# A change to a kernel

A Trainium2 kernel in raw Bass. Each change is traced through the code before it is run; then its result is given, and at the end why.

## The inputs

From the reference program:

~~~python
D_MODEL = 1024
BATCH = 1
SEQ = 512
DEPTH = 1
GRID_W = 64
CTX_LEN = 256
MIX_WIDTH = D_MODEL // 2
HEAD_DIM = 64
GQA_HEADS = MIX_WIDTH // HEAD_DIM
GQA_KV_HEADS = GQA_HEADS // 4
NA_HEADS = MIX_WIDTH // HEAD_DIM
NA_WIN_ROWS = 8
NA_WIN_COLS = 16
FOURIER_WIDTH = MIX_WIDTH
FOURIER_GROUPS = 4
FOURIER_GROUP_DIM = FOURIER_WIDTH // FOURIER_GROUPS
CONV_WIDTH = MIX_WIDTH
CONV_KERNEL = 31
N_BRANCHES = 4
N_EXPERTS = 16
N_EXPERT_GROUPS = 4
EXPERTS_PER_GROUP = N_EXPERTS // N_EXPERT_GROUPS
TOP_K = 2
EXPERT_FF = D_MODEL // 2
Q_BLOCK = 128
ROPE_THETA = 10000.0
EPS = 1e-6
ATTN_SCALE = HEAD_DIM ** -0.5
GQA_Q_WIDTH = GQA_HEADS * HEAD_DIM
GQA_KV_WIDTH = GQA_KV_HEADS * HEAD_DIM
NA_WIDTH = NA_HEADS * HEAD_DIM
PROJ_SIZES = (GQA_Q_WIDTH, GQA_KV_WIDTH, GQA_KV_WIDTH, NA_WIDTH, NA_WIDTH, NA_WIDTH,
              FOURIER_WIDTH, 2 * CONV_WIDTH, N_BRANCHES * D_MODEL)
PROJ_SPLITS = tuple(int(v) for v in np.cumsum(PROJ_SIZES)[:-1])
DEPTH_2 = 2
RET_HEADS = 4
def setup_inputs(seed=0):
    out = dict(first_inputs(seed))
    for name, value in second_inputs(seed + 1).items():
        if name != "x":
            out[name + "_2"] = value
    return out
def setup_inputs(seed=0):
    import zlib
    import numpy as np
    out = dict(_drawn_inputs(seed))
    spreads = {}
    factors = {'norm1_g': 3.274,
     'q_norm_g': 8.0,
     'k_norm_g': 8.0,
     'na_rpb': 8.0,
     'conv_b': 3.572,
     'conv_norm_g': 5.69,
     'attn_norm_w_2': 2.677,
     'ret_norm_w_2': 6.888,
     'dsa_kv_norm_w_2': 8.0,
     'final_norm_w_2': 2.669}
    for name, (base, spread) in spreads.items():
        noise = np.random.default_rng([zlib.crc32(name.encode()), seed]).standard_normal(out[name].shape)
        drawn = base * np.exp(spread * noise) if base else spread * noise
        out[name] = jnp.asarray(drawn.astype(out[name].dtype))
    for name, factor in factors.items():
        out[name] = (out[name] * factor).astype(out[name].dtype)
    return out
~~~

## The kernel

This version passes the check below. Parts that the changes do not touch are left out, as marked.

~~~python
from contextlib import ExitStack
import concourse.bass as bass
from concourse import mybir
import numpy as np
F32 = mybir.dt.float32
F32R = mybir.dt.float32r
I32 = mybir.dt.int32
ALU = mybir.AluOpType
ACT = mybir.ActivationFunctionType
AX = mybir.AxisListType
P = 128
D = 1024
S = 512
C = 256
HD = 64
NK = D // P
NT = S // P
NC = C // P
UN = 512
UK = UN // P
SCALE = HD ** -0.5
# ... lines 22 to 28 left out
NHEADS = 16
KEYS = S + C
NSEL = 128
TAKEN = -3.0e38
BIG_E = 1.0e30
WIN = 127
# ... lines 35 to 46 left out
    def at(self, name, k=1):
        v = self.n.get(name, 0) + k
        for i, adds in self.frames:
            if adds.get(name, 0):
                v = i * adds[name] + v
        return v
    def next(self, name, k=1):
        v = self.at(name, k)
        self.skip(name, k)
        return v
    def skip(self, name, k=1):
        self.n[name] = self.n.get(name, 0) + k
    def loop(self, count, body):
        key = (self.key, self.loops)
        self.loops += 1
        before = dict(self.n)
        with self.eng.Fori(0, count) as i:
            self.frames.append((i, self.turns.get(key, {})))
            body(i)
            self.frames.pop()
        got = {s: v - before.get(s, 0) for s, v in self.n.items() if v != before.get(s, 0)}
        self.turns[key] = got
        for s, v in got.items():
            self.n[s] += (count - 1) * v
# ... lines 71 to 90 left out
def program(nc, t, out, turns, only_first=False):
    ctx = ExitStack()
    with ctx:
        def sb(name, shape, dt=F32):
            return ctx.enter_context(nc.sbuf_tensor(name, shape, dt))
        def flat(ap):
            return ap.rearrange("p a b -> p (a b)")
        sems = Sems(nc, ctx)
        X = sb("X", [P, NT, D])
        BIG = sb("BIG", [P, NT * D])
        hH, hL = sb("hH", [P, NK, S], F32R), sb("hL", [P, NK, S], F32R)
        aH, aL = sb("aH", [P, UK, S], F32R), sb("aL", [P, UK, S], F32R)
        W = [sb(f"W{i}", [P, UK, UN]) for i in range(2)]
# ... lines 104 to 106 left out
        G = sb("G", [P, NK, S])
        Z = sb("Z", [P, 4, S + 2 * PADT])
        F = sb("F", [P, 2, 512])
        AT = sb("AT", [P, 3 * KEYS])
        QS = [sb(f"QS{i}", [P, S]) for i in range(2)]
        KS = [sb(f"KS{i}", [P, KEYS]) for i in range(2)]
        VS = [sb(f"VS{i}", [P, KEYS // P, HD]) for i in range(2)]
        ES = [sb(f"ES{i}", [P, 14, 64]) for i in range(2)]
# ... lines 115 to 120 left out
        IDN = sb("IDN", [P, P])
# ... lines 122 to 128 left out
        MX, MXC, NM, DEN, RD = (sb(n, [P, 2]) for n in ("MX", "MXC", "NM", "DEN", "RD"))
# ... lines 130 to 133 left out
        BKP = ctx.enter_context(nc.psum_tensor("BKP", [P, 2048], F32))
        BK = [BKP[:, i * 512:(i + 1) * 512] for i in range(4)]
        SC = ctx.enter_context(nc.psum_tensor("SCP", [P, 1024], F32))
        TP = ctx.enter_context(nc.psum_tensor("TPP", [P, 1024], F32))
        OB = [BK[0][:, 0:HD], BK[1][:, 0:HD]]
        OT = [BK[0][s * HD:(s + 1) * HD, :] for s in range(2)]
        SCS = [SC[:, :], BKP[:, 1024:2048]]
        qT_d = nc.dram_tensor("qT_scratch", (NHEADS, HD, S), F32).ap()
        kT_d = nc.dram_tensor("kT_scratch", (NHEADS, HD, KEYS), F32).ap()
        v_d = nc.dram_tensor("v_scratch", (NHEADS, KEYS, HD), F32).ap()
        yT_d = nc.dram_tensor("yT_scratch", (512, S), F32).ap()
        gate_d = nc.dram_tensor("gate_scratch", (4 * NK, P, S), F32).ap()
        rpb_d = nc.dram_tensor("rpb_scratch", (8 * 15, 64, WIN), F32).ap()
        xg_d = nc.dram_tensor("xg_scratch", (NTILE * SLOTS, D), F32).ap()
        y_d = nc.dram_tensor("y_scratch", (NTILE * SLOTS, D), F32).ap()
        XN = BIG[:].rearrange("p (t d) -> p t d", t=NT)
# ... lines 150 to 155 left out
        T1, T2 = G[:, 0:4, :], G[:, 4:8, :]
        U1, U2 = BV[:, 0:4, :], BV[:, 4:8, :]
        STB = [ST[0][:], ST[1][:], XN[:, :, 256:768]]
        RPR = G[:, 4:8, :]
        OBR = [TP[:, 0:HD], TP[:, 512:512 + HD]]
# ... lines 161 to 167 stand in the diff
        MW = [W[0][:], W[1][:], G[:, 4:8, :], AT[:, 0:UK * UN].rearrange("p (k n) -> p k n", k=UK)]
        GB, GF = AT[:, 0:D], AT[:, D:2 * D]
        DG = AT[:, 2048:2304]
        VR = F[0:V_ALL, 0, 0:P]
        CWR = F[0:NTAP, 1, :]
# ... lines 173 to 187 left out
        XB = flat(ES[0][:])[:, 0:S]
# ... lines 189 to 197 left out
        SEL, QI = G[:, 0:4, :], G[:, 4:8, :]
# ... lines 199 to 228 left out
        BANKS = [f"bank_free{j}" for j in range(4)]
        @block.sync
        def _(sp):
# ... lines 232 to 236 left out
                sp.wait_ge(sems["w_lo"], T.next("w_lo"))
                if paused:
                    sp.sem_inc(sems["paused"], 1)
# ... lines 240 to 243 left out
            def load(dst, src, name):
                sp.dma_start(dst, src).then_inc(sems[name], 16)
            def row(ap, n):
                return ap.rearrange("(o n) -> o n", o=1).to_broadcast([P, n])
            def pick(ap, l):
                return ap[bass.ds(l, 1)].rearrange("a k n -> (a k) n")
# ... lines 250 to 300 left out
                sp.sem_inc(sems["paused"], 1)
                gate_unit(u, col)
            def heads(count, base, nk, bias=None, before=None, gates=None):
                def qk(h, s):
                    for r in range(2):
                        load(QS[s][r * HD:(r + 1) * HD, :], pick(qT_d, h), f"qk_landed{s}")
                        load(KS[s][r * HD:(r + 1) * HD, 0:nk], pick(kT_d, h)[:, 0:nk], f"qk_landed{s}")
                def values(h, s):
                    load(VS[s][:, 0:nk // P, :], pick(v_d, h)[0:nk, :].rearrange("(t p) d -> p t d", p=P), f"head_landed{s}")
# ... lines 310 to 318 left out
                def later(i):
                    if gates is not None:
                        next_gates(0, i * 512 + (gates + 512))
                    for s in range(2):
                        sp.wait_ge(sems["head_lo"], T.next("head_lo"))
                        sp.sem_inc(sems["paused"], 1)
# ... lines 325 to 327 left out
                    for s in range(2):
                        if bias is None:
                            T.skip("head_nm", NT)
                        else:
                            sp.wait_ge(sems["head_nm"], T.next("head_nm", NT))
                            sp.sem_inc(sems["paused"], 1)
                            bias(i * 2 + (2 + s), s)
                        sp.wait_ge(sems["head_oe"], T.next("head_oe"))
                        sp.sem_inc(sems["paused"], 1)
# ... lines 337 to 343 left out
                sp.wait_ge(sems["head_oe"], T.next("head_oe", 2))
                sp.sem_inc(sems["paused"], 1)
            def retention_head(h, s):
                if h < 2:
                    for b in range(2):
                        sp.wait_ge(sems[f"st_written{b}"], T.at(f"st_written{b}", stored(STORES_2, b, "rv" if b else "rqk")))
                        sp.sem_inc(sems["paused"], 1)
                else:
                    sp.wait_ge(sems["ret_oe"], T.next("ret_oe", NT))
                sp.sem_inc(sems["paused"], 1)
                load(QS[s][0:HD, :], pick(qT_d, h), f"head_landed{s}")
                load(KS[s][0:HD, 0:S], pick(kT_d, h)[:, 0:S], f"head_landed{s}")
                load(VS[s][:, 0:NT, :], pick(v_d, h)[0:S, :].rearrange("(t p) d -> p t d", p=P), f"head_landed{s}")
                load(flat(ES[s][:])[:, 0:S], pick(t["k_decay"], h), f"head_landed{s}")
            def after_retention(s):
                if s == 0:
                    for b in range(3):
                        sp.wait_ge(sems[f"st_written{b}"], T.next(f"st_written{b}", stored(STORES_2, b)))
                        sp.sem_inc(sems["paused"], 1)
                sp.wait_ge(sems["ret_oe"], T.next("ret_oe", NT))
# ... lines 364 to 369 stand in the diff
                gate_unit(u, 3840 + 256 * u)
            heads(8, 0, KEYS, gates=3840)
            sp.wait_ge(sems["rpb_stored"], T.at("rpb_stored", 16 * 8))
            def na_bias(h, s):
                if isinstance(h, int) and h == 0:
                    sp.wait_ge(sems["xg_zeroed"], T.next("xg_zeroed", 16 * NTILE))
                for rr in range(2):
                    src = bass.AP(rpb_d.tensor, h * (15 * 64 * WIN) + ((1 - rr) * 64 * WIN + 63),
                                  [[WIN - 1, 64], [64 * WIN, 14], [1, 64]])
                    load(ES[s][rr * 64:(rr + 1) * 64, :, :], src, f"bias_landed{s}")
            heads(8, 8, KEYS, na_bias, gates=3840 + 2048)
# ... lines 381 to 407 left out
            def experts_weights():
                first = T.at("w_lo", 1)
# ... lines 410 to 418 left out
                for m, (n, p) in enumerate(UNITS):
                    own = n if p < 4 else n - 1
                    sp.wait_ge(sems["w_lo"], first + m - (0 if m < 2 else 2))
# ... lines 422 to 426 left out
                    if p < 4:
                        src = pick(t["w_expert_gu"][0], e)[p * 256:(p + 1) * 256, :]
                    else:
                        src = pick(t["w_expert_down"][0], e)[(p - 4) * 256:(p - 3) * 256, :]
# ... lines 431 to 444 left out
            def layer(l):
# ... lines 446 to 448 left out
                sp.sem_inc(sems["paused"], 1)
# ... lines 450 to 453 left out
                load(KNW, t["dsa_kv_norm_w_2"][bass.ds(l, 1), :].to_broadcast([P, P]), "lay_landed")
                load(RNW[:], t["ret_norm_w_2"].rearrange("l h d -> l (h d)")[bass.ds(l, 1), :].to_broadcast([P, 256]), "lay_landed")
                blk(w2, 1920, 72)
                blk(w2, 1024, 384)
                blk(w2, 0, paused=True)
                blk(w2, UN)
                blk(w2, 1992 + UN)
                blk(w2, 1992)
                retention_head(1, 1)
                retention_head(0, 0)
# ... lines 464 to 470 stand in the diff
                def chunk(c):
                    blk(pick(t["w_up_2"], l), c * UN)
                    for hf in range(2):
                        unit(t["w_down_2"][bass.ds(l, 1), bass.ds(c * UN, UN), hf * UN:(hf + 1) * UN]
# ... lines 475 to 480 stand in the diff
            for i in range(NT):
                sp.wait_ge(sems["out_ready"], T.next("out_ready"))
                sp.dma_start(out[0, i * P:(i + 1) * P, :], XN[:, i, :]).then_inc(sems["out_written"], 16)
            sp.wait_ge(sems["out_written"], T.next("out_written", 16 * NT))
        @block.gpsimd
        def _(pool):
# ... lines 487 to 490 left out
            for n in range(NTILE):
                pool.dma_start(xg_d[n * SLOTS:(n + 1) * SLOTS, :].rearrange("p (h d) -> p h d", h=2),
                               flat(ES[0][:])[:, 0:512].unsqueeze(1).to_broadcast([P, 2, 512])).then_inc(sems["xg_zeroed"], 16)
            def store(seq, name, dmas):
# ... lines 495 to 497 left out
                pool.sem_inc(sems["paused"], 1)
                for dst, src in dmas:
                    pool.dma_start(dst, src).then_inc(sems[f"st_written{s}"], 16)
            def qk(dst, s, b0=0, nb=4):
                return [(dst[2 * b:2 * b + 2].rearrange("h d s -> (h d) s"), STB[s][:, b0 + b, 0:dst.shape[2]])
                        for b in range(nb)]
# ... lines 504 to 559 left out
        def _(pe):
# ... lines 561 to 566 left out
                pe.wait_ge(sems["w_lo"], T.next("w_lo"))
# ... lines 568 to 688 left out
            def attend(count, loads, keys, PTB, read, beside=None):
                chunks = lambda n: range(0, keys(n % NT), 512)
                def scores(n):
                    s, tt = (n // NT) % 2, n % NT
                    if tt == 0:
                        pe.wait_ge(sems["head_lo"], T.next("head_lo"))
                    nk = keys(tt)
                    for c0 in range(0, nk, 512):
                        c1 = min(nk, c0 + 512)
                        dst = SCS[n % 2][:, c0:c1]
                        pe.matmul(dst, QX[s][:, tt * P:(tt + 1) * P], KX[s][:, c0:c1], start=True, stop=False,
                                  skip_group_check=True)
                        mm = pe.matmul(dst, QX[s][:, tt * P:(tt + 1) * P], KL[s][:, c0:c1], start=False, stop=True,
                                       skip_group_check=True)
                    mm.then_inc(sems["head_s"], 1)
                def turned(n):
                    pe.wait_ge(sems["head_pn"], T.next("head_pn"))
                    for c, c0 in enumerate(chunks(n)):
                        pe.wait_ge(sems["head_ptc"], T.next("head_ptc:free"))
                        bank = (n if len(chunks(n)) == 1 else c) % 2 * 512
                        for k0 in range(c0, min(c0 + 512, keys(n % NT)), P):
                            mm = pe.transpose(TP[:, bank + k0 - c0:bank + k0 - c0 + P], PR[n % 2][:, k0:k0 + P], IDN[:])
                        mm.then_inc(sems["head_pt"], 1)
                def values(s):
                    done = sum(len(chunks(tt)) for tt in range(NT))
                    pe.wait_ge(sems["head_ptc"], T.next("head_ptc:full", done))
                    pe.wait_ge(sems["head_oe"], T.next("head_oe"))
                    pe.wait_ge(sems[f"head_landed{s}"], T.next(f"head_landed{s}", 16 * loads))
                    nk = keys(NT - 1) // P
                    for kt in range(nk):
                        q0 = kt * P if keys(0) == P else 0
                        mm = pe.matmul(OT[s][:, q0:S], VS[s][:, kt, :], PTB[s][kt // 4][:, kt % 4, q0:S], start=kt == 0,
                                       stop=kt == nk - 1, skip_group_check=True)
                    mm.then_inc(sems["head_o"], 1)
                def body(first, last):
                    for n in range(2 * NT):
                        if n + 2 < 2 * NT or not last:
                            pe.wait_ge(sems[read], T.next(read))
                            scores(n + 2)
                        else:
                            T.skip(read)
                        if beside:
                            beside(n)
                        turned(n)
                        if n % NT == 0 and not (first and n == 0):
                            values(1 if n == 0 else 0)
                for b in BANKS:
                    pe.wait_ge(sems[b], T.at(b))
                pe.sem_inc(sems["head_o"], 2)
                T.skip("head_ptc:full", 2)
                scores(0)
                scores(1)
                body(True, False)
                pe.sem_inc(sems["paused"], 1)
                if count > 4:
                    T.loop(count // 2 - 2, lambda i: body(False, False))
                body(False, True)
                values(1)
                T.skip("head_ptc:free", 2)
                pe.wait_ge(sems["head_oe"], T.next("head_oe", 2))
# ... lines 749 to 754 stand in the diff
                unit((YH[i], YL[i]), 0, "F", UN, True, True)
                if i == 0:
                    pe.wait_ge(sems["cv_step"], 1)
                    for j in range(4):
                        mm = pe.matmul(SC[:, 0:512], ONE, CT[:, j, :], start=j == 0, stop=j == 3)
# ... lines 760 to 770 left out
            def rows_of(src, bank):
                for k in range(NK):
                    mm = pe.matmul(bank[:, k * P:(k + 1) * P], src[:, k * P:(k + 1) * P], IDN[:], start=True, stop=True,
                                   skip_group_check=True)
# ... lines 775 to 798 left out
            pe.matmul(TP[:, 64:128], M_ONE, RT(5).rearrange("p t e -> p (t e)"), start=True, stop=True,
                      skip_group_check=True).then_inc(sems["rt_pe"], 1)
            s0 = slot[0]
            def experts():
                first = T.at("w_lo", 1)
# ... lines 804 to 816 left out
                def unit_of(m, n, p):
                    pe.wait_ge(sems["w_lo"], first + m)
# ... lines 819 to 821 left out
                    k0 = 2 * p if up else 2 * (p - 4)
                    last = UK - 1 if not up else NK - 1
                    for kk in range(2):
                        for hf in range(2):
                            dst = BK[2 * (n % 2) + hf] if up else SC[:, hf * 512:(hf + 1) * 512]
                            c = slice(hf * 512, (hf + 1) * 512)
                            pe.matmul(dst, ah[:, k0 + kk, :], wh[:, kk, c], start=k0 + kk == 0, stop=False,
                                      skip_group_check=True)
                            pe.matmul(dst, ah[:, k0 + kk, :], wl[:, kk, c], start=False, stop=False, skip_group_check=True)
                            mm = pe.matmul(dst, al[:, k0 + kk, :], wh[:, kk, c], start=False, stop=k0 + kk == last,
                                           skip_group_check=True)
# ... lines 833 to 857 left out
            def layer(l):
                pe.wait_ge(sems["norm_xn"], T.next("norm_xn", NT))
                turn_direct(cols_of(XN), NK)
                at = iter([(n, 1 + n // 8, n % 8) for n in range(24)])
# ... lines 862 to 870 left out
                def indexed(u):
                    def go(j):
                        index()
                        if j == 3 and IXTURNS[u] == 5:
                            index()
# ... lines 876 to 893 left out
                def retention(u):
                    def go(j):
                        hd, part = (u * 4 + j) // 5, (u * 4 + j) % 5
                        s = hd % 2
                        if part == 0:
                            pe.wait_ge(sems[f"head_landed{s}"], T.next(f"head_landed{s}", 64))
                        if part < 2:
                            for kt in (2 * part, 2 * part + 1):
                                if part == 1:
                                    pe.wait_ge(sems["ret_d"], T.next("ret_d"))
                                pe.matmul(SC[:, (kt % 2) * 512:(kt % 2) * 512 + S - kt * P], KS[s][0:HD, kt * P:(kt + 1) * P],
                                          QS[s][0:HD, kt * P:S], start=True, stop=True,
                                          skip_group_check=True).then_inc(sems["ret_s"], 1)
# ... lines 907 to 934 left out
                unit(h, 4, "F", UN, False, True, each=retention(0))
                unit(h, 0, "F", UN, True, False, each=retention(1))
                unit(h, 4, "F", UN, False, True, each=retention(2))
                unit(h, 0, "T", UN, True, False, each=retention(3))
# ... lines 939 to 945 stand in the diff
                blk(h, "T")
                blk(h, "T")
                pe.wait_ge(sems["norm_xn"], T.next("norm_xn", NT))
                turn_direct(cols_of(XN), NK)
# ... lines 950 to 954 left out
                pe.sem_inc(sems["paused"], 1)
# ... lines 956 to 959 left out
        def _(act):
# ... lines 961 to 963 left out
            def hi():
# ... lines 965 to 968 left out
                act.activation(WH[s][:], W[s][:], ACT.Copy).then_inc(sems["w_hi"], 1)
# ... lines 970 to 982 left out
            def out(j, nj=4):
                act.wait_ge(sems["gemm_done"], T.at("gemm_done:out", (j + 1) * (4 // nj)))
            def copies(dst, cols=UN, nj=4, ready=None, each=None):
                def go():
                    for j in range(nj):
                        out(j, nj)
                        if each:
                            each(j)
                        act.activation(dst(j), BK[j][:, 0:cols], ACT.Copy).then_inc(sems[BANKS[j]], 1)
                    for j in range(nj, 4):
                        act.sem_inc(sems[BANKS[j]], 1)
                    if ready:
                        act.wait_ge(sems[BANKS[nj - 1]], T.at(BANKS[nj - 1]))
                        act.sem_inc(sems[ready], 1)
# ... lines 997 to 1015 left out
            def split_direct(nk, dst, scale=None):
                for k in range(nk):
                    act.wait_ge(sems["norm_tr"], T.next("norm_tr"))
                    src = TP[:, (k % 2) * 512:(k % 2) * 512 + S]
# ... lines 1020 to 1096 left out
            def gates(n, first, more):
                if more or n < 4:
                    gate_hi(1 - n // 4, n % 4)
                if n % 2:
# ... lines 1101 to 1104 left out
                    act.activation(F[:, b, :], BK[1], ACT.Sigmoid).then_inc(sems["gt_ev"], 1)
            def attend(count, keys, biased, PTB, beside=None, final=False):
                def rounded(s):
                    act.wait_ge(sems[f"qk_landed{s}"], T.next(f"qk_landed{s}", 64))
                    act.activation(QX[s], QS[s][:], ACT.Copy)
                    act.activation(KX[s][:, 0:keys(NT - 1)], KS[s][:, 0:keys(NT - 1)], ACT.Copy).then_inc(sems["head_hi"], 1)
                def exponential(n):
                    nk = keys(n % NT)
                    act.wait_ge(sems["head_nm"], T.next("head_nm"))
                    src = SB[n % 2] if biased else SCS[n % 2]
                    act.activation(PR[n % 2][:, 0:nk], src[:, 0:nk], ACT.Exp, bias=NM[:, n % 2:n % 2 + 1],
                                   scale=SCALE,
                                   accum_out=DEN[:, n % 2:n % 2 + 1]).then_inc(sems["head_exp"], 1)
                def body(last, first=False):
                    for n in range(2 * NT):
# ... lines 1120 to 1126 left out
                        if tt == 0:
                            act.wait_ge(sems["head_o"], T.next("head_o:free"))
                        for c, c0 in enumerate(range(0, keys(tt), 512)):
                            c1 = min(c0 + 512, keys(tt))
                            bank = (n if keys(tt) <= 512 else c) % 2 * 512
                            act.wait_ge(sems["head_pt"], T.next("head_pt"))
                            act.activation(PTB[s][c][:, 0:(c1 - c0) // P, tt * P:(tt + 1) * P],
                                           TP[:, bank:bank + c1 - c0].rearrange("p (k q) -> p k q", q=P),
                                           ACT.Copy).then_inc(sems["head_ptc"], 1)
                act.wait_ge(sems["head_go"], T.next("head_go"))
                act.sem_inc(sems["head_ptc"], 2)
                rounded(0)
                exponential(0)
                act.sem_inc(sems["paused"], 1)
                if beside and not final:
                    body(False, True)
# ... lines 1143 to 1148 stand in the diff
            attend(8, lambda tt: KEYS, False, PTB_1, gates)
            attend(8, lambda tt: KEYS, True, PTB_1, gates, True)
            hi()
            def skip_banks():
                for b in BANKS:
                    T.skip(b)
            def y_hi(i):
# ... lines 1156 to 1160 left out
                act.activation(YH[i], YS[i], ACT.Copy).then_inc(sems["yb_hi"], 1)
# ... lines 1162 to 1176 left out
            def spread(name):
                act.wait_ge(sems[name + "_pe"], T.next(name + "_pe"))
                act.activation(GB, SC[:], ACT.Copy).then_inc(sems[name + "_gb"], 1)
            spread("g1")
            for k in range(NK):
                act.wait_ge(sems["m_go"], T.next("m_go")) if k == 0 else None
                act.activation(hH[:, k, :], BV[:, k, :], ACT.Copy).then_inc(sems["norm_hi"], 1)
            blk()
            act.wait_ge(sems["bc_pe"], T.next("bc_pe"))
            act.activation(A2B, SC[:], ACT.Copy).then_inc(sems["bc_gb"], 1)
            act.wait_ge(sems["bc_pe"], T.next("bc_pe"))
            act.activation(B2B, TP[:], ACT.Copy).then_inc(sems["bc_gb"], 1)
# ... lines 1189 to 1199 left out
            def experts():
                done = T.at("gemm_done:out", 0)
                T.skip("gemm_done:out", 4 * NUNIT)
                free = T.at("gemm_done:w", 0)
                T.skip("gemm_done:w", 4 * (NUNIT - 1))
                def hi_of(m):
                    at = [s0, 1 - s0, 2, 3][m % 4]
# ... lines 1207 to 1246 left out
            def layer(l):
# ... lines 1248 to 1251 left out
                at = iter([(n, 1 + n // 8) for n in range(24)])
# ... lines 1253 to 1260 left out
                def indexed(u):
                    def go(j):
                        relu()
                        if j == 3 and IXTURNS[u] == 5:
                            relu()
                    return go
                def index_kw():
                    for j in range(4):
# ... lines 1269 to 1271 left out
                        act.activation(WIX[:, j, :], BK[j][:, 64:72], ACT.Copy,
                                       scale=8 ** -0.5 * 64 ** -0.5).then_inc(sems[BANKS[j]], 1)
# ... lines 1274 to 1290 left out
                def relus(u):
                    def go():
                        for j in range(4):
                            indexed(u)(j)
                    return go
                def latent_out(s, dst, src):
                    act.wait_ge(sems["uk_pe"], T.next("uk_pe"))
                    act.activation(dst, src, ACT.Copy).then_inc(sems["uk_cp"], 1)
# ... lines 1299 to 1313 left out
                latent_out(1, ST[1][:, :, 0:256], TP[:].rearrange("p (t c) -> p t c", t=NT))
# ... lines 1315 to 1318 left out
                act.sem_inc(sems["st_filled0"], 1)
                act.wait_ge(sems["ix_dve"], T.next("ix_dve", 2))
                gemm(copies(lambda j: STB[2][:, j, :], UN, 4, "st_filled2"))
                begin2("dq")
                gemm(copies(lambda j: ST[0][:, j, :], UN, 4, "st_filled0"))
# ... lines 1324 to 1330 stand in the diff
                blk()
                blk()
                squares("norm", lambda i: X[:, i, :], NT, "x5")
                act.wait_ge(sems["norm_rd"], T.next("norm_rd"))
                split_direct(NK, hH[:], lambda k: AF[:, 3, k:k + 1])
                def chunk(c, more=True):
                    def relu():
                        for j in range(5):
                            if j < 4:
                                out(j)
                                act.activation(G[:, j, :], BK[j], ACT.Relu).then_inc(sems["e_sig"], 1)
                            if j:
                                act.wait_ge(sems[BANKS[j - 1]], T.at(BANKS[j - 1]))
                                act.activation(aH[:, j - 1, :], F[:, (j - 1) % 2, :], ACT.Copy).then_inc(sems["hid_hi"], 1)
# ... lines 1345 to 1349 left out
                act.sem_inc(sems["paused"], 1)
# ... lines 1351 to 1364 left out
        def _(v):
# ... lines 1366 to 1370 left out
            def link(ins):
                ins.then_inc(sems[link_sem], 1)
                v.wait_ge(sems[link_sem], T.next(link_sem))
# ... lines 1374 to 1377 left out
                v.tensor_tensor(WL[s][:], W[s][:], WH[s][:].bitcast(F32), ALU.subtract).then_inc(sems["w_lo"], 1)
# ... lines 1379 to 1462 left out
            v.sem_inc(sems["w_lo"], 2)
# ... lines 1464 to 1522 left out
            def attend(count, keys, bias, put_out, load_incs, other=None, beside=None):
                def remainders(s):
                    nk = keys(NT - 1)
                    v.wait_ge(sems["head_hi"], T.next("head_hi"))
                    v.tensor_tensor(QX[s][HD:P, :], QS[s][HD:P, :], QX[s][HD:P, :].bitcast(F32), ALU.subtract)
                    v.tensor_tensor(KL[s][:, 0:nk], KS[s][:, 0:nk], KX[s][:, 0:nk].bitcast(F32),
                                    ALU.subtract).then_inc(sems["head_lo"], 1)
                def top(n, bias):
                    nk = keys(n % NT)
                    if n % NT == 0 and load_incs:
                        v.wait_ge(sems[f"bias_landed{n // NT}"], T.next(f"bias_landed{n // NT}", load_incs))
                    v.wait_ge(sems["head_s"], T.next("head_s"))
                    c = n % 2
                    if bias is None:
                        link(v.tensor_reduce(MX[:, c:c + 1], SCS[c][:, 0:nk], AX.X, ALU.max))
                    else:
                        v.sem_inc(sems["paused"], 1)
                        bias(n // NT, n % NT, SCS[c], SB[c], MX[:, c:c + 1])
                    v.tensor_scalar(NM[:, c:c + 1], MX[:, c:c + 1], -SCALE, None, ALU.mult).then_inc(
                        sems["head_nm"], 1)
                def normalise(n):
                    c, nk = n % 2, keys(n % NT)
                    v.wait_ge(sems["head_exp"], T.next("head_exp"))
# ... lines 1546 to 1548 left out
                def put(i, s):
                    v.wait_ge(sems["head_o"], T.next("head_o"))
                    put_out(i, s)
                def body(i, first, last, bias, bias_next):
# ... lines 1553 to 1566 left out
                v.wait_ge(sems["w_lo"], T.at("w_lo", 0))
                v.sem_inc(sems["head_go"], 1)
                v.sem_inc(sems["head_oe"], 2)
# ... lines 1570 to 1574 left out
                else:
                    body(0, True, False, bias, bias)
                    body(1, False, False, bias, other)
                    bias = other
                done = 1 if other is None else 2
                v.sem_inc(sems["paused"], 1)
# ... lines 1581 to 1584 left out
                v.wait_ge(sems["head_oe"], T.at("head_oe", 0))
            def to_stage(b):
                def go(i, s):
                    v.tensor_copy(ST[b][s * HD:(s + 1) * HD, bass.ds(i, 1), :].rearrange("p a q -> p (a q)"),
                                  OT[s]).then_inc(sems["head_oe"], 1)
                return go
            v.wait_ge(sems["fo_b"], T.next("fo_b", 4))
            v.wait_ge(sems["st_written1"], T.at("st_written1", stored(STORES_1, 1, "nv")))
            def gate_lo(u, q):
                c = slice(q * 512, (q + 1) * 512)
                v.wait_ge(sems["gt_hi"], T.next("gt_hi"))
                v.tensor_tensor(GWL[u][:, c], GWS[u][:, c], GWH[u][:, c].bitcast(F32), ALU.subtract).then_inc(sems["gt_lo"], 1)
            def conv_taps(j0):
                def go(i, n):
                    if n < 4 or j0 == 0 or not (isinstance(i, int) and i == 3):
                        gate_lo(1 - n // 4, n % 4)
                    if isinstance(i, int) and i * 2 * NT + n == NTAP:
                        return
                    at = n if isinstance(i, int) and i == 0 else i * (2 * NT) + n
                    for j in (j0, j0 + 1):
                        x, w = Z[:, j, bass.ds(at, S)], CW[:, j, bass.ds(at, 1)]
                        if isinstance(i, int) and i == 0 and n == 0:
                            ins = v.tensor_scalar(CU[:, j, :], x, w, None, ALU.mult)
                        else:
                            ins = v.scalar_tensor_tensor(CU[:, j, :], x, w, CU[:, j, :], ALU.mult, ALU.add)
                    link(ins)
                return go
# ... lines 1612 to 1617 stand in the diff
            def na_bias(s, tt, sc, sb, most):
                if tt == 0:
                    link(v.scalar_tensor_tensor(ES[s][:], ES[s][:], 1 / SCALE,
                                                MSK[:].unsqueeze(1).to_broadcast([P, 14, 64]), ALU.mult, ALU.add))
                    v.sem_inc(sems["paused"], 1)
                j0 = 2 * (NT - 1 - tt)
                add_max(sb[:, 0:S], sc[:, 0:S], flat(ES[s][:, j0:j0 + 8, :]), MXC[:, 0:1])
                link(add_max(sb[:, S:KEYS], sc[:, S:KEYS], RNW[:], MXC[:, 1:2]))
                link(v.tensor_tensor(most, MXC[:, 0:1], MXC[:, 1:2], ALU.max))
            v.wait_ge(sems["st_written0"], T.at("st_written0", stored(STORES_1, 0, "fourier")))
# ... lines 1628 to 1631 left out
            def y_lo(i):
                v.wait_ge(sems["yb_hi"], T.next("yb_hi"))
                v.tensor_tensor(YL[i], YS[i], YH[i].bitcast(F32), ALU.subtract).then_inc(sems["yb_used"], 1)
# ... lines 1635 to 1654 left out
            def gated(i, hb):
                def go():
                    v.wait_ge(sems[f"gt_back{hb}"], 16 * (i + 1))
                    for j in range(4):
                        dst = BV[:, hb * 4 + j, :] if i == 0 else F[:, j % 2, :]
                        out(j)
                        v.tensor_tensor(dst, BK[j], GTS[hb][:, j, :], ALU.mult).then_inc(sems[BANKS[j]], 1)
                        if i:
                            v.wait_ge(sems[BANKS[j]], T.at(BANKS[j]))
                            link(v.tensor_tensor(BV[:, hb * 4 + j, :], BV[:, hb * 4 + j, :], F[:, j % 2, :], ALU.add))
                    v.wait_ge(sems[BANKS[3]], T.at(BANKS[3]))
                    v.sem_inc(sems["gt_used"], 1)
# ... lines 1667 to 1813 left out
                def go():
                    for j in range(4):
                        out(j)
                        if j >= 2:
                            v.wait_ge(sems["hid_lo"], T.next("hid_lo"))
                        make(F[:, j % 2, :], j).then_inc(sems[BANKS[j]], 1)
                        if j:
                            rest(j - 1)
                    rest(3)
                    v.wait_ge(sems["hid_lo"], T.next("hid_lo", 2))
# ... lines 1824 to 1829 left out
                        sems["w_lo"], 1)
# ... lines 1831 to 1876 left out
            def layer(l):
# ... lines 1878 to 1901 left out
                        v.sem_inc(sems["paused"], 1)
                        link(v.max(TOP[:], IX[tt]))
                        v.sem_inc(sems["paused"], 1)
# ... lines 1905 to 1928 left out
                def retained(q):
                    hd, part = q // 5, q % 5
# ... lines 1931 to 1941 left out
                def retention_norm(q):
# ... lines 1943 to 1992 left out
                            selected(2)
                    if u % 2:
                        skip_banks()
                selected(3)
# ... lines 1997 to 2017 stand in the diff
                split_direct(2, hH[:], hL[:])
                blk(add_x(0, False))
                blk(add_x(1, False, "x5"))
                link(v.tensor_copy(AF[:, 3, :], VT[:, bass.ds(l * 8 + V_MLP, 8)]))
                normed("norm", lambda i: X[:, i, :], XN, NT)
                split_direct(NK, hH[:], hL[:], lambda k: AF[:, 3, k:k + 1])
                def chunk(c, more=True):
                    def relu_squared(dst, j):
                        v.wait_ge(sems["e_sig"], T.next("e_sig"))
                        return v.tensor_tensor(dst, BK[j], G[:, j, :], ALU.mult)
# ... lines 2028 to 2031 left out
                v.sem_inc(sems["paused"], 1)
# ... lines 2033 to 2097 left out
~~~

## The check

Each version is built for the chip and then run in the instruction-level simulator with its race detector on. The run must end, and the outputs must be finite and agree with the reference within bounds. A version can fail by a data race, a semaphore race, a deadlock, NaN or inf, wrong values, a read of memory that it has not written, or a refusal by the build. The simulator fills memory that was never written with NaN and refuses most reads of bytes that still belong to an earlier tile.

## Change 1, to the kernel above

~~~diff
--- before.py
+++ after.py
@@ -161,7 +161,10 @@
         PR = [AT[:, b * KEYS:(b + 1) * KEYS] for b in range(2)]
         SB = [AT[:, 2 * KEYS:3 * KEYS], flat(W[1][:, 2:4, :])[:, 0:KEYS]]
         PTB_1 = [(W[0][:], W[1][:, 0:2, :]), (BV[:, 0:4, :], BV[:, 4:6, :])]
-        PTB_2 = [(W[0][:],), (XN[:, :, 256:768],)]
+        PT2 = [W[0][:], XN[:, :, 256:768]]
+        SC2, OT2, RD2 = [SC[:, 0:512], BK[2]], BK[0], BK[1]
+        RDW = F[:, 1, :].rearrange("p (s t c) -> p s t c", s=2, t=NT)
+        YF = F[:, 0, :]
         QX = [flat(WH[s][:])[:, 0:S] for s in range(2)]
         KX = [flat(WH[s][:])[:, S:S + KEYS] for s in range(2)]
         KL = [flat(WH[s][:])[:, S + KEYS:S + 2 * KEYS] for s in range(2)]
@@ -364,6 +367,32 @@
                 sp.sem_inc(sems["paused"], 1)
                 if s == 0:
                     load(XB, t["k_dilbias"], "xb_landed")
+            def mixed_heads():
+                def qk(h, s):
+                    for r in range(2):
+                        load(QS[s][r * HD:(r + 1) * HD, :], pick(qT_d, h), f"qk_landed{s}")
+                        load(KS[s][r * HD:(r + 1) * HD, 0:S], pick(kT_d, h)[:, 0:S], f"qk_landed{s}")
+                def values(h, s):
+                    load(VS[s][:, 0:NT, :], pick(v_d, h)[0:S, :].rearrange("(t p) d -> p t d", p=P), f"head_landed{s}")
+                for s in range(2):
+                    after_retention(s)
+                    qk(4 + s, s)
+                for s in range(2):
+                    values(4 + s, s)
+                T.skip("head_o", 2)
+                def later(i):
+                    for s in range(2):
+                        sp.wait_ge(sems["head_lo"], T.next("head_lo"))
+                        sp.sem_inc(sems["paused"], 1)
+                        qk(i * 2 + (6 + s), s)
+                    for s in range(2):
+                        sp.wait_ge(sems["head_o"], T.next("head_o"))
+                        sp.sem_inc(sems["paused"], 1)
+                        values(i * 2 + (6 + s), s)
+                T.loop(5, later)
+                T.skip("head_lo", 2)
+                sp.wait_ge(sems["head_o"], T.next("head_o", 2))
+                sp.sem_inc(sems["paused"], 1)
             for s in range(2):
                 sp.wait_ge(sems[f"st_written{s}"], T.at(f"st_written{s}", stored(STORES_1, s, "nv" if s else "kv")))
             for u in range(2):
@@ -464,7 +493,7 @@
                 blk(w2, 1992 + 2 * UN)
                 retention_head(2, 0)
                 retention_head(3, 1)
-                heads(12, 4, S, before=after_retention)
+                mixed_heads()
                 wo = pick(t["w_out_2"], l)
                 blk(wo, 0)
                 blk(wo, UN)
@@ -475,6 +504,7 @@
                              .rearrange("a k n -> (a k) n"))
                 sp.sem_inc(sems["paused"], 1)
                 T.loop(FF // UN, chunk)
+            T.skip("head_o", 2 * 10)
             if not only_first:
                 T.loop(2, layer)
                 load(GF, row(t["final_norm_w_2"], D), "gf_landed")
@@ -749,6 +779,60 @@
             attend(8, 1, lambda tt: KEYS, PTB_1, "head_exp", gates)
             T.skip("head_nm", 8 * NT)
             attend(8, 1, lambda tt: KEYS, PTB_1, "head_nm", gates)
+            T.skip("head_exp", 8 * NT)
+            def mixed_attention():
+                def scores(n):
+                    s, tt = (n // NT) % 2, n % NT
+                    if tt == 0:
+                        pe.wait_ge(sems["head_lo"], T.next("head_lo"))
+                    dst, qx = SC2[n % 2][:, 0:(tt + 1) * P], QX[s][:, tt * P:(tt + 1) * P]
+                    pe.matmul(dst, qx, KX[s][:, 0:(tt + 1) * P], start=True, stop=False, skip_group_check=True)
+                    pe.matmul(dst, qx, KL[s][:, 0:(tt + 1) * P], start=False, stop=True,
+                              skip_group_check=True).then_inc(sems["head_s"], 1)
+                def turned(n):
+                    pe.wait_ge(sems["head_exp"], T.next("head_exp"))
+                    pe.wait_ge(sems["head_ptc"], T.next("head_ptc:free"))
+                    for kt in range(n % NT + 1):
+                        c0 = n % 2 * 512 + kt * P
+                        mm = pe.transpose(TP[:, c0:c0 + P], PR[n % 2][:, kt * P:(kt + 1) * P], IDN[:])
+                    mm.then_inc(sems["head_pt"], 1)
+                def values(s, free=True):
+                    pe.wait_ge(sems["head_ptc"], T.next("head_ptc:full", NT))
+                    if s == 0 and free:
+                        pe.wait_ge(sems["head_y"], T.next("head_y"))
+                    pe.wait_ge(sems[f"head_landed{s}"], T.next(f"head_landed{s}", 16))
+                    rows = slice(s * HD, (s + 1) * HD)
+                    for kt in range(NT):
+                        pe.matmul(OT2[rows, kt * P:S], VS[s][:, kt, :], PT2[s][:, kt, kt * P:S], start=kt == 0,
+                                  stop=kt == NT - 1, skip_group_check=True)
+                    pe.wait_ge(sems["head_rd"], T.next("head_rd", NT))
+                    for tt in range(NT):
+                        mm = pe.matmul(RD2[rows, tt * P:(tt + 1) * P], RDW[:, s, tt, :], IDN[:], start=True, stop=True,
+                                       skip_group_check=True)
+                    mm.then_inc(sems["head_o"], 1)
+                def body(first, last):
+                    for n in range(2 * NT):
+                        if n + 2 < 2 * NT or not last:
+                            pe.wait_ge(sems["head_nm"], T.next("head_nm"))
+                            scores(n + 2)
+                        else:
+                            T.skip("head_nm")
+                        turned(n)
+                        if n % NT == 0 and not (first and n == 0):
+                            values(1 if n == 0 else 0, not first)
+                for b in BANKS:
+                    pe.wait_ge(sems[b], T.at(b))
+                pe.sem_inc(sems["head_o"], 2)
+                T.skip("head_ptc:full", 2)
+                scores(0)
+                scores(1)
+                body(True, False)
+                pe.sem_inc(sems["paused"], 1)
+                T.loop(4, lambda i: body(False, False))
+                body(False, True)
+                values(1)
+                T.skip("head_ptc:free", 2)
+                pe.wait_ge(sems["head_y"], T.next("head_y"))
             for i in range(4):
                 pe.wait_ge(sems["yb_used"], i + 1)
                 unit((YH[i], YL[i]), 0, "F", UN, True, True)
@@ -939,7 +1023,7 @@
                 unit(h, 4, "T", UN, False, True, each=retention(4))
                 pe.wait_ge(sems["ret_oe"], T.next("ret_oe", 2))
                 pe.wait_ge(sems["sel_done"], T.next("sel_done"))
-                attend(12, 1, lambda tt: (tt + 1) * P, PTB_2, "head_nm")
+                mixed_attention()
                 pe.wait_ge(sems["mix_ready"], T.next("mix_ready"))
                 turn_direct(cols_of(XN), 2)
                 pe.wait_ge(sems["norm_lo"], T.next("norm_lo", 2))
@@ -1143,6 +1227,45 @@
                 T.loop(count // 2 - (2 if beside and not final else 1), lambda i: body(False))
                 body(True)
                 T.skip("head_o:free", 2)
+            def mixed_attention():
+                def rounded(s):
+                    act.wait_ge(sems[f"qk_landed{s}"], T.next(f"qk_landed{s}", 64))
+                    act.activation(QX[s], QS[s][:], ACT.Copy)
+                    act.activation(KX[s][:, 0:S], KS[s][:, 0:S], ACT.Copy).then_inc(sems["head_hi"], 1)
+                def exponential(n):
+                    nk = (n % NT + 1) * P
+                    act.wait_ge(sems["head_nm"], T.next("head_nm"))
+                    act.activation(PR[n % 2][:, 0:nk], SB[n % 2][:, 0:nk], ACT.Exp, bias=NM[:, n % 2:n % 2 + 1], scale=-1.0,
+                                   accum_out=DEN[:, n % 2:n % 2 + 1]).then_inc(sems["head_exp"], 1)
+                def output(i):
+                    act.wait_ge(sems["head_y"], T.next("head_y"))
+                    act.activation(hH[:, bass.ds(i + 2, 1), :].rearrange("p a q -> p (a q)"), YF, ACT.Copy).then_inc(
+                        sems["head_yh"], 1)
+                def body(i, first, last):
+                    for n in range(2 * NT):
+                        s, tt = n // NT, n % NT
+                        if n + 1 < 2 * NT or not last:
+                            exponential((n + 1) % (2 * NT))
+                        if tt == 1 and not (last and s == 1):
+                            rounded(1 - s)
+                        if tt == 0:
+                            act.wait_ge(sems["head_o"], T.next("head_o:free"))
+                        act.wait_ge(sems["head_pt"], T.next("head_pt"))
+                        act.activation(PT2[s][:, 0:tt + 1, tt * P:(tt + 1) * P],
+                                       TP[:, n % 2 * 512:n % 2 * 512 + (tt + 1) * P].rearrange("p (k q) -> p k q", q=P),
+                                       ACT.Copy).then_inc(sems["head_ptc"], 1)
+                        if n == 2 and not first:
+                            output(i - 1)
+                act.wait_ge(sems["head_go"], T.next("head_go"))
+                act.sem_inc(sems["head_ptc"], 2)
+                rounded(0)
+                exponential(0)
+                body(0, True, False)
+                act.sem_inc(sems["paused"], 1)
+                T.loop(4, lambda i: body(i + 1, False, False))
+                body(5, False, True)
+                output(5)
+                T.skip("head_o:free", 2)
             act.sem_inc(sems["gt_ev"], 1)
             for q in range(4):
                 gate_hi(0, q)
@@ -1324,7 +1447,7 @@
                 begin2("dv")
                 gemm(copies(lambda j: ST[1][:, j, :], UN, 4, "st_filled1"), None, False)
                 act.wait_ge(sems["sel_done"], T.next("sel_done"))
-                attend(12, lambda tt: (tt + 1) * P, True, PTB_2)
+                mixed_attention()
                 act.wait_ge(sems["mix_ready"], T.next("mix_ready"))
                 hi()
                 split_direct(2, hH[:])
@@ -1612,6 +1735,60 @@
             for q in range(4):
                 gate_lo(0, q)
             attend(8, lambda tt: KEYS, None, to_stage(1), 0, beside=conv_taps(0))
+            def mixed_attention(chosen, dilated, beside):
+                def remainders(s):
+                    v.wait_ge(sems["head_hi"], T.next("head_hi"))
+                    v.tensor_tensor(QX[s][HD:P, :], QS[s][HD:P, :], QX[s][HD:P, :].bitcast(F32), ALU.subtract)
+                    v.tensor_tensor(KL[s][:, 0:S], KS[s][:, 0:S], KX[s][:, 0:S].bitcast(F32),
+                                    ALU.subtract).then_inc(sems["head_lo"], 1)
+                def top(n, bias):
+                    c, tt = n % 2, n % NT
+                    nk = (tt + 1) * P
+                    v.wait_ge(sems["head_s"], T.next("head_s"))
+                    v.sem_inc(sems["paused"], 1)
+                    v.tensor_tensor_reduce(SB[c][:, 0:nk], SC2[c][:, 0:nk], bias(tt), -SCALE, -TAKEN, ALU.add, ALU.min,
+                                           NM[:, c:c + 1]).then_inc(sems["head_nm"], 1)
+                def inverse(n):
+                    v.wait_ge(sems["head_exp"], T.next("head_exp"))
+                    v.reciprocal(RDW[:, n // NT, n % NT, :], DEN[:, n % 2:n % 2 + 1].to_broadcast([P, HD])).then_inc(
+                        sems["head_rd"], 1)
+                def put(i):
+                    v.wait_ge(sems["head_o"], T.next("head_o"))
+                    link(v.tensor_copy(YF, RD2))
+                    v.tensor_tensor(YF, OT2, YF, ALU.mult).then_inc(sems["head_y"], 1)
+                def put_rest(i):
+                    v.wait_ge(sems["head_yh"], T.next("head_yh"))
+                    part = lambda ap: ap[:, bass.ds(i + 2, 1), :].rearrange("p a q -> p (a q)")
+                    v.tensor_tensor(part(hL), YF, part(hH).bitcast(F32), ALU.subtract)
+                def body(i, first, last, bias, bias_next):
+                    for n in range(2 * NT):
+                        s, tt = n // NT, n % NT
+                        if n + 1 < 2 * NT or not last:
+                            top((n + 1) % (2 * NT), bias if n + 1 < 2 * NT else bias_next)
+                        if n == 0 and not first:
+                            v.wait_ge(sems["head_o"], T.next("head_o"))
+                        inverse(n)
+                        if first:
+                            beside(n)
+                        if tt == 1 and not (last and s == 1):
+                            remainders(1 - s)
+                        if n == 1 and not first:
+                            put(i - 1)
+                        if n == 3 and not first:
+                            put_rest(i - 1)
+                v.wait_ge(sems["w_lo"], T.at("w_lo", 0))
+                v.sem_inc(sems["head_go"], 1)
+                T.skip("head_o", 2)
+                remainders(0)
+                top(0, chosen)
+                body(0, True, False, chosen, chosen)
+                body(1, False, False, chosen, dilated)
+                v.sem_inc(sems["paused"], 1)
+                T.loop(3, lambda i: body(i + 2, False, False, dilated, dilated))
+                body(5, False, True, dilated, dilated)
+                v.wait_ge(sems["head_o"], T.next("head_o"))
+                put(5)
+                put_rest(5)
             def add_max(dst, sc, add, most):
                 return v.tensor_tensor_reduce(dst, sc, add, 1.0, TAKEN, ALU.add, ALU.max, most)
             link(v.memset(RNW[:], 0.0))
@@ -1997,21 +2174,8 @@
                 v.sem_inc(sems["sel_done"], 1)
                 T.skip("ret_oe", 4 * NT)
                 v.wait_ge(sems["ret_oe"], T.at("ret_oe", 0))
-                def biased(src):
-                    def go(s, tt, sc, sb, most):
-                        nk = (tt + 1) * P
-                        link(add_max(sb[:, 0:nk], sc[:, 0:nk], src(tt, nk), most))
-                    return go
-                def to_split(k0):
-                    def go(i, s):
-                        part = lambda ap: ap[s * HD:(s + 1) * HD, bass.ds(i + k0, 1), :].rearrange("p a q -> p (a q)")
-                        link(v.tensor_copy(part(hH), OT[s]))
-                        v.tensor_tensor(part(hL), OT[s], part(hH).bitcast(F32), ALU.subtract).then_inc(sems["head_oe"], 1)
-                    return go
                 v.wait_ge(sems["xb_landed"], T.next("xb_landed", 16))
-                attend(12, lambda tt: (tt + 1) * P, biased(lambda tt, nk: SEL[:, tt, 0:nk]), to_split(2), 0,
-                       biased(lambda tt, nk: XB[:, S - nk:S]),
-                       lambda i, n: retention_norm(n) if isinstance(i, int) and i == 0 else None)
+                mixed_attention(lambda tt: SEL[:, tt, 0:(tt + 1) * P], lambda tt: XB[:, S - (tt + 1) * P:S], retention_norm)
                 v.sem_inc(sems["mix_ready"], 1)
                 lo()
                 v.sem_inc(sems["es_free"], 1)
~~~

### Trace

1. Hunks in order.
 - Names: `PTB_2` becomes `PT2` (`W[0]`, `XN[:, :, 256:768]`). New views are `SC2` (first `SC` bank, `BK[2]`), `OT2` (`BK[0]`), `RD2` (`BK[1]`), `RDW` (`F[:, 1]`, 2·4·64 = 512 floats) and `YF` (`F[:, 0]`).
 - Sync: `mixed_heads` replaces `heads(12, 4, S, ...)`. `T.skip("head_o", 2 * 10)` precedes the layers.
 - PE: `T.skip("head_exp", 8 * NT)` and a new `mixed_attention`, with `head_rd`, `head_y`, `head_o`.
 - ACT: `mixed_attention` with `output`, writing `hH` and incrementing `head_yh`.
 - DVE: `mixed_attention` with a fused add/scale/min, `inverse`, `put`, `put_rest`. The old `biased` and `to_split` go.

2. Trip counts. PE runs body, loop(4), body = 6. ACT runs 0, loop(4), 5 = 6. DVE runs 0, 1, loop(3), 5 = 6. SP loads heads 4 and 5, then five trips of `i * 2 + (6 + s)`, ending at 14 and 15. Twelve heads everywhere.

3. Carried counts on `head_o`. Each early attend gives 2 + 8 = 10 increments, two give 20, matching SP's skip. A layer gives 2 + 12 = 14. SP: skip 2, ten in the loop, two at the end. DVE: skip 2, two in each of five bodies, two at the end. ACT: 12 waits on `head_o:free`, then skip 2. All 14. PE's `head_exp` was waited in the first attend only, and the skip of 32 covers the second. `head_nm` had the opposite skip.

4. Other counts. `head_lo`: one initial, then n = 1 and n = 5 with the last omitted, giving 12; PE waits 12 times, SP waits 10 and skips 2. `head_ptc`: 2 + 48; PE free 48 + 2, full 2 + 12·4. `head_rd`: 48 against 12 waits of 4. `head_y`: 6 from `put`; PE waits in bodies 1..5 and once at the end, ACT 5 + 1. `head_yh`: 6 and 6. Balanced across layer trips.

5. Does a score bank get overwritten early? PE waits `head_nm` for n, then `scores(n + 2)` into the same `SC2[n % 2]`. `top(n)` increments `head_nm` on the instruction that reads that bank. Banks alternate between SC and BKP, so DVE and PE are never in the same one. Closed.

6. `SB`, `NM`, `DEN`, `PR`. `top(n+1)` overwrites the `SB` and `NM` read by `exponential(n-1)`; `inverse(n-1)` has already waited that `head_exp`. `DEN[n % 2]` is rewritten by `exponential(n+2)`, gated by `top(n+2)`, which follows `inverse(n)` on DVE's FIFO. `exponential(n+1)` overwrites the `PR` of n-1 after ACT waited `head_pt` for n-1. Closed.

7. Transpose banks and `PT2`. The free wait for n needs value n + 1 against an initial 2, so copies through n-2 are complete, which is the same TP bank's prior user. For pair i slot 0, ACT's `head_o:free` asks 2i + 1, meaning 2i - 1 value groups finished, the last being pair i-1 slot 0. Slot 1 asks one more. `PT2[s]` is free each time. The copies for tt write key blocks 0..tt, and the value matmul reads only `kt * P:S`, all of them written.

8. `RDW` reuse. Body i at n = 0 waits `head_o` for pair i-1 slot 0 before `inverse(0)`; `put(i-1)` at n = 1 waits slot 1 before `inverse(4)`. `values(s)` waits four more `head_rd` first. The `head_o` increment sits on the last reciprocal matmul, and TensorE matmuls complete in program order. Closed.

9. `OT2`/`RD2`. `values(0)` of pair i runs at PE n = 4 and waits `head_y` i, so `put(i-1)` has finished both reads. `values(1)` follows it on PE. The first pair is covered by the BANKS waits. `put` reads only after slot 1's `head_o`. Is there an illegal dual PSUM read? `tensor_copy(YF, RD2)` is linked, then the multiply takes one PSUM input and `YF`. Legal by the Trainium skill's PSUM page.

10. Do the four `start=True` matmuls in one `RD2` bank destroy one another? The Trainium skill's PSUM page says first_mm clears bits over bank and quadrants, not data. Each writes its own 128 columns and none accumulates. In `OT2`, the first matmul covers all 512 columns of 64 rows (two whole quadrants) and the rest accumulate. Slot 1 occupies other quadrants. The output [64, 128] of `RDW.T @ IDN` is the reciprocal per query on each head row. Correct orientation.

11. `YF` and h. `put(i)` at n = 1 of body i+1; ACT `output` at n = 2 waits `head_y`; `put_rest` at n = 3 waits `head_yh`. The next `put` comes after that `put_rest`. hH and hL slots run i + 2 = 2..7, with slot 0's head in rows 0..63 and slot 1's in 64..127, as before.

12. Deadlock, middle body. DVE at n = 0 waits slot 0 of the last pair, produced at PE's previous n = 4, whose `head_y` came at the previous n = 1. DVE `put` needs PE n = 0: `head_nm(0)`, `head_exp(0)`, and the previous pair's copies and inverses, all earlier. ACT n = 2 needs that `put` and `head_pt(2)`; PE reaches it with `head_lo` from DVE n = 1, issued before `put`. DVE n = 3 needs `head_s(4)`, from PE n = 2, and ACT's n = 2 output. SP waits slot 1 of pair i before loading q/k for pair i+2; those are wanted at ACT n = 5 of body i+1, after that `head_o` at n = 0. No cycle.

13. Arithmetic. The fused call is taken as scale applied after the add, consistent with its use at 1.0 in `add_max`. It stores -SCALE·(s+b), with NM its minimum; Exp at scale -1.0 with bias NM gives exp(SCALE·(x - max)). A fill even as low as `TAKEN` stays finite. Normalising after the value product, by columns of queries, is equivalent.

14. The removed end wait. The old attend ended with `v.wait_ge(sems["head_oe"], ...)`; now `put_rest(5)` has no increment and `mix_ready` is a sequencer increment. Can PE read hL early? PE next transposes XN, then waits `norm_lo` 2, produced by DVE's later `split_direct`. The Trainium skill states VectorE is strict FIFO, so hL is finished. `hH` was finished at `head_yh`. `BK[0..1]` are protected by PE's final `head_y`, and W by SP's final `head_o`.

15. F's other users and the first body. Does `retention_norm`, which runs beside n = 0..7 of pair 0 while `RDW` is filled, use F? Its lines are left out; no printed line of it touches F. The definitions behind `sems[...]` for the new names are also left out.

16. Forecast: the riskiest access is the unsignalled final `put_rest` write to hL, closed by `norm_lo` from the following DVE `split_direct`. The riskiest reuse is `RDW`, closed by the `head_o` wait at n = 0. No printed fault remains, so a pass is expected, with the unseen body of `retention_norm` as the residual risk.

Verdict before the run: it passes the check (chance of passing: 80 in 100).

### Result

The version passed the check.

## Why change 1 passed

A near version failed with a data race:

~~~text
RaceCondition: Single-core race (core 0)
WRITE(W0) without proper synchronization with prior op WRITE(W0) which is Activation instruction #968, but this WRITE is only synchronized with Activation instructions through #966. The current op is SDMA packets on HWDGE queue of SP (qSPDynamicHW) engines 0,1,2,3,4,5,6,7,8,9,10,11,12,13,14,15 (#505 on engine 0).
Prior Instruction I-12636 : ACT Activation wait:S[head_pt]>=R[Activation_tmp_12633] out=[dt.float32@W0_set:[[2048, 128], [1, 128]]] in=[dt.float32@TPP_set:[[1024, 128], [1, 128]], 0, 1, 0] func=ActivationFunctionType.Copy  update:S[head_ptc]++1
[cut]
~~~

From that version to this one:

~~~diff
--- before.py
+++ after.py
@@ -392,5 +392,6 @@
                 T.loop(5, later)
                 T.skip("head_lo", 2)
-                T.skip("head_o", 2)
+                sp.wait_ge(sems["head_o"], T.next("head_o", 2))
+                sp.sem_inc(sems["paused"], 1)
             for s in range(2):
                 sp.wait_ge(sems[f"st_written{s}"], T.at(f"st_written{s}", stored(STORES_1, s, "nv" if s else "kv")))
~~~

The easiest place to break is the end of `mixed_heads`. `PT2 = [W[0][:], XN[:, :, 256:768]]` keeps slot 0's transposed probabilities in a weight buffer, and right after `mixed_heads()` sync issues `blk(wo, 0)`.

The five trips of `later` wait `head_o` ten times. After `T.skip("head_o", 2)` they reach 12 in the layer's count. Two of those are PE's `pe.sem_inc(sems["head_o"], 2)`, so ten value groups are covered, pairs 0 to 4. Pair 5's copies into `W[0]` are not.

The line that holds is `sp.wait_ge(sems["head_o"], T.next("head_o", 2))`. It reaches 14, all twelve groups. Each group's `head_o` follows PE's wait on `head_ptc:full`, so ACT's copies have finished and PE has read them.

The near version only counted: `T.skip("head_o", 2)`. Its message names a sync-queue DMA writing W0 against Activation #968, a Copy out of `TPP` of one 128-column block that increments `head_ptc`. The width fits the tt = 0 copy, most likely of the last pair's slot 0; the load is likely `blk(wo, 0)`. The rule comes from the code and the message: `T.skip` moves a count and orders nothing.

The trace in hindsight. The forecast was right. Step 14 decided it with "W by SP's final `head_o`", on step 3's count of 14; the near run confirms that clause. Step 16 nevertheless ranked the `hL` write riskiest, and no run shows that one failing.

Recounted: `head_o` 14, `head_lo` 12, `head_ptc` 50, `head_rd` 48, `head_y` and `head_yh` 6 each.

Step 13 guessed the fused operand order ("is taken as"); step 15 rested on left-out lines of `retention_norm`; step 14 took `hL` completion from a FIFO queue, which by itself orders issue. The pass settles all three for the checker, not for the chip.

To carry over. When a sequence parks data in a buffer that a DMA queue refills next, check that the queue's last real wait covers the final user. A count advanced by `skip` balances later waits but orders nothing.
